# A change to a kernel

A Trainium2 kernel in raw Bass. Each change is traced through the code before it is run; then its result is given, and at the end why.

## The inputs

From the reference program:

~~~python
D_MODEL = 1024
BATCH = 1
SEQ = 256
DEPTH = 1
DEC_BATCH = 1
DEC_SEQ = 1024
PAST_LEN = 128
SSD_D_INNER = 1024
SSD_HEAD_DIM = 64
SSD_N_HEADS = SSD_D_INNER // SSD_HEAD_DIM
SSD_N_GROUPS = 2
SSD_D_STATE = 64
SSD_CONV = 5
SSD_CHUNK = 128
SSD_CONV_DIM = SSD_D_INNER + 2 * SSD_N_GROUPS * SSD_D_STATE
ATTN_HEADS = 8
ATTN_HEAD_DIM = 64
ATTN_V_DIM = 2 * ATTN_HEAD_DIM
ATTN_QK_WIDTH = ATTN_HEADS * 2 * ATTN_HEAD_DIM
ATTN_V_WIDTH = ATTN_HEADS * ATTN_V_DIM
Q_BLOCK = 128
REL_BUCKETS = 32
REL_MAX_DIST = 128
PEER_N_KEYS = 128
PEER_N_EXPERTS = PEER_N_KEYS * PEER_N_KEYS
PEER_HEADS = 8
PEER_D_KEY = 128
PEER_TOPK = 16
PEER_TOKEN_BLOCK = 128
IN_WIDTH = SSD_D_INNER + SSD_CONV_DIM + 2 * SSD_N_HEADS + 2 * ATTN_QK_WIDTH + ATTN_V_WIDTH + 2 * D_MODEL
EPS = 1e-6
kernel_name = "hybrid_ssd_diffattn_peer_encoder"
~~~

The reference program's inputs, by name, type and shape:

~~~text
x_prompt: float32 [1, 256, 1024]
x_sample: float32 [1, 1024, 1024]
rel_bias: float32 [32, 8]
norm1_gain: float32 [1, 1024]
w_in: float32 [1, 1024, 7456]
conv_w: float32 [1, 5, 1, 1280]
conv_b: float32 [1, 1280]
dt_bias_f: float32 [1, 16]
dt_bias_b: float32 [1, 16]
a_log_f: float32 [1, 16]
a_log_b: float32 [1, 16]
d_skip: float32 [1, 16]
ssd_norm_gain: float32 [1, 1024]
w_ssd_proj: float32 [1, 1024, 1024]
q_norm_gain: float32 [1, 64]
k_norm_gain: float32 [1, 64]
lambda_q1: float32 [1, 64]
lambda_k1: float32 [1, 64]
lambda_q2: float32 [1, 64]
lambda_k2: float32 [1, 64]
subln_gain: float32 [1, 128]
w_attn_proj: float32 [1, 1024, 1024]
w_out: float32 [1, 1024, 1024]
norm2_gain: float32 [1, 1024]
peer_w_q: float32 [1, 1024, 1024]
peer_sub_keys: float32 [1, 2, 128, 64]
peer_u: float32 [1, 16384, 1024]
peer_v: float32 [1, 16384, 1024]
~~~

## The kernel

This version passes the check below. Parts that the changes do not touch are left out, as marked.

~~~python
import math
from contextlib import ExitStack
import concourse.bass as bass
from concourse import mybir
F32 = mybir.dt.float32
U32 = mybir.dt.uint32
ALU = mybir.AluOpType
ACT = mybir.ActivationFunctionType
AX = mybir.AxisListType
P = 128
D = 1024
DC = D // P
PROMPT, SAMPLE = 256, 1024
T = PROMPT + SAMPLE
TB = T // P
# ... lines 16 to 18 left out
SSD_HEADS, SSD_HD, STATE = 16, 64, 64
# ... lines 20 to 24 left out
KEYS, TOPK, PHEADS = 128, 16, 8
# ... lines 26 to 34 left out
class Chain:
    def __init__(self, eng, sem, base=0):
        self.eng, self.sem, self.n = eng, sem, base
# ... lines 38 to 40 left out
    def settle(self):
        self.eng.wait_ge(self.sem, self.n)
# ... lines 43 to 57 left out
def constants(nc, ctx):
    c = Consts(nc)
    c.ident = ctx.enter_context(nc.sbuf_tensor("ident", [P, P], F32))
    c.ones = ctx.enter_context(nc.sbuf_tensor("ones", [P, P], F32))
# ... lines 62 to 75 left out
def project(nc, c, x, gain1, w_feat, w_v, conv_w, conv_b, feat, v_tok, dt_tok):
    with ExitStack() as ctx:
        sb = lambda n, s, d=F32: ctx.enter_context(nc.sbuf_tensor(n, s, d))
        sem = c.semaphore
        FR = mybir.dt.float32r
        PASSES = ((0, 0), (0, 1), (1, 0))
        opening = sb("opening", [P, 2 * (PADW + CONVW)])
        x_in = [opening[:, b * D:(b + 1) * D] for b in range(2)]
# ... lines 84 to 98 left out
        turned = [ctx.enter_context(nc.psum_tensor(f"turned{b}", [P, 4, P], F32)) for b in range(2)]
# ... lines 100 to 103 left out
        ms_done, x_scaled, x_turned = sem("p_ms_done"), sem("p_x_scaled"), sem("p_x_turned")
# ... lines 105 to 110 left out
        stored = [c.software_semaphore(f"p_stored{b}") for b in range(2)]
# ... lines 112 to 122 left out
        with nc.Block() as block:
# ... lines 124 to 150 left out
            def _(act):
                def part_hi(piece, b, loads, dst, wide=D):
                    act.wait_ge(raw_in[b], 16 * loads)
                    nc.scalar.activation(dst, raw[b][:, 0:wide], ACT.Copy).then_inc(w_hi, 1)
                def x_part_hi(n):
                    for q in range(2):
                        act.wait_ge(xt_done, 2 * n + q + 1)
                        nc.scalar.activation(xn[0][:, 4 * q:4 * q + 4, n * P:(n + 1) * P], xt[q][:], ACT.Copy).then_inc(x_hi, 1)
                def square(n):
# ... lines 160 to 165 left out
                    nc.scalar.activation(x_sq, x_in[b][:], ACT.Square, accum_out=ms[:, b:b + 1]).then_inc(sq_done, 1)
# ... lines 167 to 242 left out
                for j in range(TB // 2):
                    act.wait_ge(tile_done[0], HALF + j + 1)
                    act.wait_ge(stored[0], (HALF + 2 * j) * 16)
                    nc.scalar.activation(thirds(out[0]), acc[0][:, :, 0:VN], ACT.Copy).then_inc(evacuated[0], 1)
            @block.vector
            def _(dve):
                dve.wait_ge(g1_in, 16)
                def scale_turned(n):
                    for q in range(2):
                        dve.wait_ge(x_turned, n * 2 + q + 1)
# ... lines 253 to 256 left out
                def x_part_lo(n):
                    at = (slice(None), slice(4, 8), slice(n * P, (n + 1) * P))
                    dve.wait_ge(x_hi, 2 * n + 2)
                    nc.vector.tensor_tensor(xn[1][at], xt[1][:], xn[0][at].bitcast(F32), ALU.subtract).then_inc(x_lo[1], 1)
# ... lines 261 to 265 left out
                for n in range(TB):
# ... lines 267 to 272 left out
                    if n >= 2:
                        dve.wait_ge(x_turned, 2 * (n - 1))
                    nc.vector.tensor_scalar(x_nrm[b][:], x_in[b][:], ms[:, b:b + 1], None, ALU.mult).then_inc(x_scaled, 1)
# ... lines 276 to 307 left out
            def _(pe):
# ... lines 309 to 322 left out
                for n in range(TB):
# ... lines 324 to 326 left out
                    for q in range(2):
# ... lines 328 to 331 left out
                        last.then_inc(x_turned, 1)
# ... lines 333 to 360 left out
            def _(pool):
                def part_lo(piece, b, hi, lo, wide=D):
                    pool.wait_ge(w_hi, piece + 1)
                    nc.gpsimd.tensor_tensor(lo, raw[b][:, 0:wide], hi.bitcast(F32), ALU.subtract).then_inc(w_lo, 1)
                def x_part_lo(n):
                    at = (slice(None), slice(0, 4), slice(n * P, (n + 1) * P))
                    pool.wait_ge(x_hi, 2 * n + 1)
                    nc.gpsimd.tensor_tensor(xn[1][at], xt[0][:], xn[0][at].bitcast(F32), ALU.subtract).then_inc(x_lo[0], 1)
# ... lines 369 to 414 left out
def ssd(nc, c, feat, dt_tok, vec32, d_col, gain, yn_feat):
    QUADS, C4 = 4, 4 * SSD_HD
    EB = 4
    steps = []
# ... lines 419 to 421 left out
    NS = len(steps)
# ... lines 423 to 426 left out
    UNITS = TB // 2
    TURNS_AT = {4 + j: (j,) for j in range(UNITS)}
    STEPS_AT = {5: (0,), 6: (1,), 7: (2,), 8: (3,), 9: (4, 5), 10: (6,), 11: (7,)}
    def ahead(table, n):
        q, at = divmod(n, TB)
        return [(q + 1, i) for i in table.get(at, ())] + [(q, i) for i in table.get(at + TB, ()) if q]
    FR = mybir.dt.float32r
    with ExitStack() as ctx:
        sb = lambda n, s, d=F32: ctx.enter_context(nc.sbuf_tensor(n, s, d))
        ps = lambda n, s: ctx.enter_context(nc.psum_tensor(n, s, F32))
        sem = c.semaphore
        upto, since = sb("upto", [P, P]), sb("since", [P, P])
        neg = [sb(f"neg{d}", [P, P], FR) for d in range(2)]
        ident_r = sb("ident_r", [P, P], FR)
        pick_r = sb("pick_r", [P, 2 * TB], FR)
        rows = sb("rows", [P, 4, 512], FR)
        dcol, gcol = sb("dcol", [P, 8]), sb("gcol", [P, 8])
        dt = sb("dt", [P, TB, 32])
        a = sb("a", [P, TB, 32])
        ncs = sb("ncs", [P, 2, TB, 16])
        wst = sb("wst", [P, 2, TB, 16])
        dec = sb("dec", [P, TB, 16])
        over = [sb(f"over{j}", [P, T]) for j in range(2)]
        bT, cT = sb("bT", [P, T]), sb("cT", [P, T])
# ... lines 451 to 453 left out
        xT = [[sb(f"xT{j}", [P, T]) for j in range(2)], [bT, cT]]
        zT = [sb(f"zT{j}", [P, T]) for j in range(2)]
        x_tok = [sb(f"x_tok{b}", [P, TB, C4]) for b in range(2)]
        xw = [[sb(f"xw{j}{d}", [P, C4]) for d in range(2)] for j in range(2)]
        after, before, zero = (t[:, 0:P] for t in (xw[0][0], xw[0][1], xw[1][0]))
        neg_f = [t[:, P:2 * P] for t in (xw[0][0], xw[0][1])]
        pick_f = xw[1][0][:, P:P + 2 * TB]
        spare = x_tok[1].rearrange("p a b -> p (a b)")
        tmp = [spare[:, 320 * j:320 * (j + 1)].rearrange("p (a b) -> p a b", b=32) for j in range(4)]
        acol = spare[:, 1280:1312]
        v32 = spare[:, 1312:1376].rearrange("p (a b) -> p a b", b=32)
        prev = [sb(f"prev{b}", [P, TB, C4]) for b in range(2)]
# ... lines 466 to 478 stand in the diff
        place = {ch: i for i, ch in enumerate(TURN_ORDER)}
        small_in, bc_in = sem("s_small_in"), sem("s_bc_in")
        masks = sem("s_masks")
        dve_a, act_a, pe_a = sem("s_dve_a"), sem("s_act_a"), sem("s_pe_a")
        dup_in = sem("s_dup_in")
# ... lines 484 to 492 stand in the diff
        wst_ready, dve_q = sem("s_wst_ready"), sem("s_dve_q")
        sq_done, sum_done, root_done = sem("s_sq_done"), sem("s_sum_done"), sem("s_root_done")
        norm_done, out_stored, sem_recip = sem("s_norm_done"), sem("s_out_stored"), sem("s_recip_done")
# ... lines 496 to 498 left out
        with nc.Block() as block:
            @block.sync
            def _(sp):
                sp.dma_start(v32[:], vec32.unsqueeze(0).broadcast_to([P, 2, 32])).then_inc(small_in, 16)
                with nc.allow_non_contiguous_dma(reason="32 step sizes of a token"):
                    sp.dma_start(dt[:], dt_tok.rearrange("(c p) n -> p c n", p=P)).then_inc(small_in, 16)
                for j, dst in enumerate((bT, cT)):
                    sp.dma_start(dst[:], feat[row_b + j * P:row_b + (j + 1) * P, :]).then_inc(bc_in, 16)
                sp.dma_start(dcol[:], d_col).then_inc(small_in, 16)
                sp.dma_start(gcol[:], gain).then_inc(small_in, 16)
                def load_x(q):
                    for j in range(2):
                        row = ROW_XBC + (2 * q + j) * P
                        sp.dma_start(xT[q % 2][j][:], feat[row:row + P, :]).then_inc(x_in[q % 2], 16)
# ... lines 513 to 517 left out
                sp.wait_ge(bc_in, 32)
                for g in range(2):
                    for half in range(2):
                        sp.dma_start(cdup[64 * half:64 * half + 64, g, :], cT[64 * g:64 * g + 64, :]).then_inc(dup_in, 16)
                load_z(0)
                sp.wait_ge(act_a, 6 + 2 * TB)
                sp.wait_ge(dup_in, 64)
# ... lines 525 to 537 left out
            def _(pool):
# ... lines 539 to 541 left out
                pool.memset(zero[:], 0.0).then_inc(masks, 1)
                pool.wait_ge(masks, 1)
                sel = lambda out, in_, op, fill, l, k: pool.affine_select(
                    out=out[:], in_=in_[:], compare_op=op, fill=fill, base=0, pattern=[[l, P]], channel_multiplier=k)
                sel(upto, c.ones, ALU.is_ge, 0.0, 1, -1)
                sel(since, c.ones, ALU.is_ge, 0.0, -1, 1)
                sel(after, c.ones, ALU.is_gt, 0.0, -1, 1)
                sel(before, c.ones, ALU.is_gt, 0.0, 1, -1)
                sel(neg_f[0], zero, ALU.is_ge, -1e30, 1, -1)
                sel(neg_f[1], zero, ALU.is_ge, -1e30, -1, 1).then_inc(masks, 1)
                picks = pick_f.rearrange("p (d c) -> p d c", d=2)
                for j in range(2):
# ... lines 554 to 560 stand in the diff
                nc.gpsimd.tensor_copy(pick_r[:], pick_f).then_inc(masks, 1)
                pool.wait_ge(masks, 6)
                pool.wait_ge(wst_ready, 1)
                def weigh(q, k):
                    pool.wait_ge(x_tok_done, q * UNITS + min(k + 1, UNITS))
                    if q * NS + k >= 2:
                        pool.wait_ge(states_done, q * NS + k - 1)
                    for d, ch in enumerate(steps[k]):
                        ins = nc.gpsimd.tensor_tensor(
                            xw[k % 2][d].rearrange("p (h e) -> p h e", h=4), x_tok[q % 2][:, place[ch], :].rearrange("p (h e) -> p h e", h=4),
                            wst[:, d, ch, 4 * q:4 * q + 4].unsqueeze(2).broadcast_to([P, 4, 64]), ALU.mult)
# ... lines 572 to 581 stand in the diff
                act.wait_ge(dve_a, 1)
                nc.scalar.activation(tmp[1][:], tmp[0][:], ACT.Abs).then_inc(act_a, 1)
                act.wait_ge(act_a, 1)
                nc.scalar.activation(tmp[1][:], tmp[1][:], ACT.Exp, scale=-1.0).then_inc(act_a, 1)
                nc.scalar.activation(acol[:], v32[:, 1, :], ACT.Exp).then_inc(act_a, 1)
                act.wait_ge(dve_a, 2)
# ... lines 588 to 593 stand in the diff
                for d in range(2):
                    ins = nc.scalar.activation(dec[64 * d:64 * d + 64].rearrange("p c h -> p (c h)"),
                                               first[4 + d][64 * d:64 * d + 64, 0:160], ACT.Exp)
                ins.then_inc(act_a, 1)
# ... lines 598 to 608 stand in the diff
                        act.wait_ge(y_done, n - EB + 1)
                    nc.scalar.activation(ecs[n % EB].rearrange("p a b -> p (a b)"), plain, ACT.Exp).then_inc(ecs_done, 1)
                def exp_decays(n):
                    q, ch = divmod(n, TB)
                    for d in range(2):
                        act.wait_ge(masked, 2 * n + d + 1)
                        for h in range(4):
                            ins = nc.scalar.activation(e[n % EB][d][:, h, :], ring[(2 * n + d) % 3][:, h * P:(h + 1) * P], ACT.Exp,
                                                       bias=ncs[:, d, ch, 4 * q + h:4 * q + h + 1])
# ... lines 618 to 625 stand in the diff
                    exp_decays(n)
                    for qn, u in ahead(TURNS_AT, n):
                        if qn < QUADS:
                            act.wait_ge(y_done, (qn - 1) * TB)
                            keep_turned(qn, u)
# ... lines 631 to 633 left out
                        act.wait_ge(sum_done, k - 1)
                    nc.scalar.activation(xT[0][k % 2][:], y_all[:, k, :], ACT.Square).then_inc(sq_done, 1)
                for g in range(2):
                    act.wait_ge(root_done, 2 * g + 1)
# ... lines 638 to 673 stand in the diff
                    if q:
                        pe.wait_ge(x_tok_done, q * UNITS + u)
                    bank = turn_bank[u % 2] if q == 0 else turn_bank[0]
                    for i, ch in enumerate(TURN_ORDER[2 * u:2 * u + 2]):
                        for j in range(2):
# ... lines 679 to 699 stand in the diff
                    if q:
                        pe.wait_ge(scanned, q * NS + k)
                    elif k >= 2:
                        pe.wait_ge(scanned, k - 1)
                    bank = state_bank[1] if q else state_bank[0][k % 2]
                    for d, ch in enumerate(steps[k]):
# ... lines 706 to 711 stand in the diff
                        pe.wait_ge(scanned, (q + 1) * NS)
                    pe.wait_ge(m_done, n + 1)
                    pe.wait_ge(ce_done, n + 1)
                    if n >= 2:
                        pe.wait_ge(y_read, n - 1)
                    for h in range(4):
                        o = py[n % 2][64 * (h % 2):64 * (h % 2) + 64, (h // 2) * P:(h // 2 + 1) * P]
# ... lines 719 to 733 stand in the diff
                    for qn, u in ahead(TURNS_AT, n):
                        if qn < QUADS:
                            pe.wait_ge(x_in[qn % 2], 32 * (qn // 2 + 1))
                            turn_x(qn, u)
                    if n >= 3:
                        outputs(n - 3)
                    for qn, k in ahead(STEPS_AT, n):
                        if qn < QUADS:
                            states(qn, k)
# ... lines 743 to 750 left out
            def _(dve):
                pa = Chain(dve, dve_a)
                dve.wait_ge(small_in, 64)
                dq = Chain(dve, dve_q)
                tf = [t[:] for t in tmp]
                nc.vector.tensor_tensor(tf[0], dt[:], v32[:, 0:1, :].broadcast_to([P, TB, 32]), ALU.add).then_inc(dve_a, 1)
                dve.wait_ge(act_a, 2)
                nc.vector.tensor_scalar(tf[2], tf[1], 1.0, None, ALU.add).then_inc(dve_a, 1)
                dve.wait_ge(act_a, 4)
                dq.link(nc.vector.tensor_scalar(tf[2], tf[2], 1.0, None, ALU.subtract))
                dq.link(nc.vector.tensor_scalar(dt[:], tf[2], 0.0, None, ALU.is_equal))
                dq.link(nc.vector.tensor_tensor(tf[2], tf[2], dt[:], ALU.add))
                dq.link(nc.vector.tensor_tensor(tf[3], tf[3], dt[:], ALU.add))
                dq.link(nc.vector.reciprocal(tf[2], tf[2]))
                dq.link(nc.vector.tensor_tensor(tf[3], tf[3], tf[2], ALU.mult))
                dq.link(nc.vector.tensor_tensor(tf[3], tf[3], tf[1], ALU.mult))
                dq.link(nc.vector.tensor_scalar(tf[0], tf[0], 0.0, None, ALU.max))
                dq.link(nc.vector.tensor_tensor(dt[:], tf[3], tf[0], ALU.add))
# ... lines 769 to 785 stand in the diff
                        out=ncs[:, d], in0=first[d][:, 0:160].rearrange("p (c h) -> p c h", h=16),
                        scalar=-1.0, in1=tmp[1][:, :, 16 * d:16 * d + 16], op0=ALU.mult, op1=ALU.add).then_inc(dve_a, 1)
                dve.wait_ge(act_a, 6)
# ... lines 789 to 812 stand in the diff
                        r = slice(64 * d, 64 * d + 64)
                        ins = nc.vector.tensor_tensor(prev[q % 2][r, ch, :], scan_t[r, :], bank[r, :], ALU.add)
                    ins.then_inc(scanned, 1)
                def matrix(n):
                    q, ch = divmod(n, TB)
                    dve.wait_ge(ecs_done, n + 1)
                    nc.vector.tensor_tensor(ecs[n % EB][:], ecs[n % EB][:],
                                            cdup[:, q // 2:q // 2 + 1, ch * P:(ch + 1) * P].broadcast_to([P, 4, P]),
                                            ALU.mult).then_inc(ce_done, 1)
                    m = e[n % EB][0][:]
                    dve.wait_ge(exp_done, 2 * n + 2)
# ... lines 824 to 826 left out
                def add_skip(n):
                    q, ch = divmod(n, TB)
                    dve.wait_ge(y_done, n + 1)
                    for j in range(2):
                        ins = nc.vector.scalar_tensor_tensor(
                            out=y_all[:, 2 * q + j, ch * P:(ch + 1) * P], in0=xT[q % 2][j][:, ch * P:(ch + 1) * P],
                            scalar=dcol[:, 2 * q + j:2 * q + j + 1], in1=py[n % 2][:, j * P:(j + 1) * P],
                            op0=ALU.mult, op1=ALU.add)
                    ins.then_inc(y_read, 1)
                def gate_quad(q):
                    dve.wait_ge(y_read, (q + 1) * TB)
                    dve.wait_ge(z_in, 32 * (q + 1))
                    for j in range(2):
# ... lines 840 to 857 stand in the diff
                        advance(qn, k)
                    if n % TB == 2 and n > TB:
                        gate_quad(n // TB - 1)
                for g in range(2):
                    dve.wait_ge(sum_done, 4 * g + 4)
                    for s, (t0, tn) in enumerate(SPANS):
# ... lines 864 to 872 left out
def attention(nc, c, feat, v_tok, rel_bias, bucket_hot, q_gain, k_gain, lam_vecs, sub_gain, o_feat):
    LEFT = SAMPLE - P
    STRIP = LEFT + SAMPLE
    RT = 2 * SAMPLE
# ... lines 877 to 895 left out
    POOLED = 640
    assert NB % EB == 0 and NG == 3
    with ExitStack() as ctx:
        sb = lambda n, s, d=F32: ctx.enter_context(nc.sbuf_tensor(n, s, d))
        ps = lambda n, s: ctx.enter_context(nc.psum_tensor(n, s, F32))
        sem = c.semaphore
# ... lines 902 to 909 left out
        FR = mybir.dt.float32r
# ... lines 911 to 940 left out
        strip_in = [sem(f"a_strip_in{b}") for b in range(2)]
        pool_c = sem("a_pool_c")
        pre_in, pre_sq, pre_sum = [sem(f"a_pre_in{j}") for j in range(4)], sem("a_pre_sq"), sem("a_pre_sum")
        tab_done, tab_out, lam_step, exp_lam = sem("a_tab_done"), sem("a_tab_out"), sem("a_lam_step"), sem("a_exp_lam")
# ... lines 945 to 951 stand in the diff
        share_done, scaled, part_done = sem("a_share_done"), sem("a_scaled"), sem("a_part_done")
        w_done, w_turned = sem("a_w_done"), sem("a_w_turned")
        tr_done = [sem(f"a_tr_done{b}") for b in range(2)]
        tr_read = [sem(f"a_tr_read{b}") for b in range(2)]
# ... lines 956 to 958 left out
        with nc.Block() as block:
            @block.sync
            def _(sp):
                for dst, src in ((rel[:], rel_bias), (hot, bucket_hot), (qg[:], q_gain), (kg[:], k_gain), (sg_[:], sub_gain)):
                    sp.dma_start(dst, src).then_inc(small_in, 16)
                sp.dma_start(lamv[:], lam_vecs.unsqueeze(0).broadcast_to([P, 4, HD])).then_inc(small_in, 16)
# ... lines 965 to 968 left out
                for h in range(HEADS):
                    if h:
                        sp.wait_ge(spread_read, 6 * h)
# ... lines 972 to 999 left out
            def _(pool):
# ... lines 1001 to 1019 left out
                def pick_head(h):
                    pool.wait_ge(spread, 6 * h)
                    for j in range(2):
                        ins = nc.gpsimd.tensor_copy(pick_st[:, j:j + 1, :], pick[:, h + 8 * j:h + 8 * j + 1, :])
                    ins.then_inc(picked, 1)
# ... lines 1025 to 1036 left out
            def _(act):
# ... lines 1038 to 1050 left out
                nc.scalar.activation(rtab_sb, scf[0:HEADS, :], ACT.Copy).then_inc(tab_copied, 1)
                act.wait_ge(rinv_done, 1)
                nc.scalar.activation(rpart[0][0:ROWS, :], rinv[0:ROWS, :], ACT.Copy).then_inc(rinv_hi, 1)
                def turn_copy(n, h):
                    for u, k, nk in uses[n]:
# ... lines 1056 to 1059 left out
                        nc.scalar.activation(wT[g][:, k:k + nk, col:col + P], tr[u % 2][:, 0:nk, :],
                                             ACT.Copy).then_inc(tr_read[u % 2], 1)
                def keep_output(g, h):
                    q0, qn = groups[g][0], groups[g][1]
                    act.wait_ge(pv_done[g], h + 1)
                    nc.scalar.activation(o_all[:, bass.ds(h, 1), q0:q0 + qn].rearrange("p a t -> p (a t)"),
                                         po[PO[g]][:, 0:qn], ACT.Copy).then_inc(po_read[PO[g]], 1)
# ... lines 1067 to 1072 left out
                def head(h, first=False):
                    for n in range(NB):
# ... lines 1075 to 1080 left out
                        for m in range(2):
                            nc.scalar.activation(e[b][m][:, 0:keys], e[b][m][:, 0:keys], ACT.Exp, bias=nmx[b][:, m:m + 1],
                                                 accum_out=sm[b][:, m:m + 1]).then_inc(exp_done, 1)
# ... lines 1084 to 1111 left out
                nc.scalar.activation(rpart[0][0:ROWS, :], rinv[0:ROWS, :], ACT.Copy).then_inc(rinv_hi, 1)
            @block.tensor
            def _(pe):
# ... lines 1115 to 1128 left out
                def spread_norms(h):
                    pe.wait_ge(picked, h + 1)
# ... lines 1131 to 1133 left out
                    for r in range(6):
                        t0, tn = SPANS[r % 3]
                        if r >= 4:
                            pe.wait_ge(spread_read, 6 * h + r - 3)
                        for j in range(2):
                            rows = slice(32 * (r % 3), 32 * (r % 3) + 32)
                            last = nc.tensor.matmul(sc[:, r % 4, 0:tn], pick_st[rows, r // 3, :], rpart[j][rows, 0:tn],
                                                    start=(j == 0), stop=(j == 1))
                        last.then_inc(spread, 1)
                def scores(n, h):
                    q0, k0, keys = blocks[n][:3]
                    kn = min(512, keys)
                    for s in range(0, keys, 512):
                        for m in range(2):
                            rows = slice(64 * m, 64 * m + 64)
# ... lines 1149 to 1163 left out
                def values(g, h, part=0, parts=1):
                    _, qn, k0, keys = groups[g]
# ... lines 1166 to 1179 left out
                def head(h, first=False, more=True):
                    pe.wait_ge(spread_read, 6 * h + 6)
# ... lines 1182 to 1218 left out
                for r in range(3 * HEADS):
                    t0, tn = SPANS[r % 3]
                    if r >= 4:
                        pe.wait_ge(spread_read, 6 * HEADS + r - 3)
                    for j in range(2):
                        rows = slice(32 * (r % 3), 32 * (r % 3) + 32)
                        last = nc.tensor.matmul(sc[:, r % 4, 0:tn], pick_or[rows, r // 3, :], rpart[j][rows, 0:tn],
                                                start=(j == 0), stop=(j == 1))
                    last.then_inc(spread, 1)
            @block.vector
            def _(dve):
# ... lines 1230 to 1280 left out
                def combine(n, h):
                    b, keys = n % EB, blocks[n][2]
                    before = [j for j in range(n + 1) if blocks[j][2] > POOLED]
# ... lines 1284 to 1288 left out
                def head(h, odd, first=False, more=True):
# ... lines 1290 to 1323 left out
def mix(nc, c, feat, yn_feat, o_feat, w_ssd, w_attn, w_out, wo, mixed):
    FR = mybir.dt.float32r
    PASSES = ((0, 0), (0, 1), (1, 0))
    NT = 2 * DC
    with ExitStack() as ctx:
        sb = lambda n, s, d=F32: ctx.enter_context(nc.sbuf_tensor(n, s, d))
        sem = c.semaphore
# ... lines 1331 to 1347 left out
        with nc.Block() as block:
            @block.sync
            def _(sp):
                def load_piece(k):
                    rows = (yn_feat, o_feat)[k // DC][k % DC * P:(k % DC + 1) * P, :]
# ... lines 1353 to 1465 left out
def route(nc, c, x, wo, gain2, xn, w_q, keys, h_tok, hn_tok, routed, xn2_feat, expert_tok, gate_tok):
# ... lines 1467 to 1470 left out
    with ExitStack() as ctx:
        sb = lambda n, s, d=F32: ctx.enter_context(nc.sbuf_tensor(n, s, d))
        ps = lambda n, s: ctx.enter_context(nc.psum_tensor(n, s, F32))
        sem = c.semaphore
# ... lines 1475 to 1506 left out
        x_in = [sem(f"r_x_in{b}") for b in range(2)]
# ... lines 1508 to 1516 left out
        shift_done, exp_done, turned, kept, stored = (sem(f"r_{n}") for n in ("shift_done", "exp_done", "turned", "kept", "stored"))
        with nc.Block() as block:
# ... lines 1519 to 1549 left out
            def _(pool):
# ... lines 1551 to 1557 left out
                for n in range(TB - 1):
                    pool.wait_ge(marked[1], n + 1)
                    for j, rows in ((0, slice(0, 8)), (1, slice(8, 16))):
                        pool.wait_ge(marked[j], n + 1)
                        h4 = hit[j].rearrange("p (h s) r -> p h s r", h=PHEADS)
# ... lines 1563 to 1576 left out
            def _(act):
# ... lines 1578 to 1612 left out
                def keep_turned(n):
                    act.wait_ge(turned, n + 1)
                    nc.scalar.activation(out[:, :, n * P:(n + 1) * P], turn_ps[:, 0:3, :], ACT.Copy).then_inc(kept, 1)
# ... lines 1616 to 1717 left out
            def _(dve):
# ... lines 1719 to 1743 left out
                def block_of(n, more):
# ... lines 1745 to 1752 left out
                    def settle():
                        dve.wait_ge(dve_q, n * PER + links[0])
                        beat()
# ... lines 1756 to 1832 left out
                def fold_last(j):
                    n, rows = TB - 1, slice(8 * j, 8 * j + 8)
                    dve.wait_ge(marked[j], n + 1)
                    h4 = hit[j].rearrange("p (h s) r -> p h s r", h=PHEADS)
# ... lines 1837 to 1854 left out
def spread_gates(nc, c, routed, routed_stored, gates):
# ... lines 1856 to 1864 left out
    with ExitStack() as ctx:
        sb = lambda n, s, d=F32: ctx.enter_context(nc.sbuf_tensor(n, s, d))
        sem = c.semaphore
# ... lines 1868 to 1872 left out
        first = [sb(f"g_first{b}", [P, GRP, KEYS]) for b in range(RING)]
# ... lines 1874 to 1885 left out
        stored = [c.software_semaphore(f"g_stored{b}") for b in range(2)]
# ... lines 1887 to 2010 left out
def experts(nc, c, xs, xn2_feat, h_tok, hn_tok, gates, gates_stored, gain2_row, expert_tok, gate_tok, u_exp, v_exp, u_rows, y):
    FR = mybir.dt.float32r
# ... lines 2013 to 2017 left out
    HELD = 4
    ORING = 4
    OT, RT = 2 * DB, 2 * (DB - 1)
# ... lines 2021 to 2025 left out
    ring = lambda t: t if t < 2 * HELD else t - 2
    bank = lambda t, odd: (RT * odd + ring(t)) % ORING
    assert 2 * RT % ORING == 0 and RB % GB == 0 and TURN % 2 == 0
    with ExitStack() as ctx:
        sb = lambda n, s, d=F32: ctx.enter_context(nc.sbuf_tensor(n, s, d))
        ps = lambda n, s: ctx.enter_context(nc.psum_tensor(n, s, F32))
        sem = c.semaphore
# ... lines 2033 to 2048 left out
        x_in = [sem(f"e_x_in{k}") for k in range(DC)]
# ... lines 2050 to 2063 left out
        with nc.Block() as block:
# ... lines 2065 to 2189 left out
            def _(pe):
# ... lines 2191 to 2201 left out
                def second_product(p, t, odd, first, last):
                    blk, half = t // 2, t % 2
# ... lines 2204 to 2221 left out
                def quarter(p, q, odd, tiles, chunks, first, last=False):
# ... lines 2223 to 2229 left out
                    for n, (back, t) in enumerate(tiles):
                        upto = done + chunks[n]
# ... lines 2232 to 2399 left out
def encoder_block(nc, a, y):
# ... lines 2401 to 2409 left out
    with ExitStack() as ctx:
        expert_tok = ctx.enter_context(nc.sbuf_tensor("expert_tok", [P, GB, KEYS], U32))
        gate_tok = ctx.enter_context(nc.sbuf_tensor("gate_tok", [P, GB, KEYS], F32))
        with ExitStack() as front:
# ... lines 2414 to 2421 left out
            with nc.sbuf_tensor("xn2", [P, DC, T], F32) as xn2, nc.sbuf_tensor("wo", [P, DC, D], F32) as wo:
# ... lines 2423 to 2432 left out
def rows(w):
# ... lines 2434 to 2438 left out
    first = (0, 1, 2, 3, 4, 5, 6, 7, 8, 12, 16, 23, 32, 46, 64, 91)
# ... lines 2440 to 2488 left out
    got = np.asarray(run_bass_kernel_spmd(nc, [arrays], core_ids=[0]).results[0]["out_y"])
    return got[:PROMPT].reshape(given["x_prompt"].shape), got[PROMPT:].reshape(given["x_sample"].shape)
~~~

## The check

Each version is built for the chip and then run in the instruction-level simulator with its race detector on. The run must end, and the outputs must be finite and agree with the reference within bounds. A version can fail by a data race, a semaphore race, a deadlock, NaN or inf, wrong values, a read of memory that it has not written, or a refusal by the build. The simulator fills memory that was never written with NaN and refuses most reads of bytes that still belong to an earlier tile.

## Change 1, to the kernel above

~~~diff
--- before.py
+++ after.py
@@ -466,13 +466,13 @@
         scan_t = sb("scan_t", [P, C4])
         e_all = sb("e_all", [P, 2 * EB, 4, P])
         e = [[e_all[:, 2 * b + d] for d in range(2)] for b in range(EB)]
-        a_set = e_all.rearrange("p (d q) h m -> p d (q h) m", d=2)
+        cs_set = e_all[:, 0:4].rearrange("p q h m -> p (q h) m")
         ecs = [sb(f"ecs{b}", [P, 4, P]) for b in range(EB)]
         y_all = sb("y_all", [P, 8, T])
         seg = ps("seg", [P, 4, 512])
         turn_bank = [ps(f"turn_bank{b}", [P, 512]) for b in range(2)]
         py = [ps(f"py{b}", [P, 512]) for b in range(2)]
-        state_bank = [t[:, 0:C4] for t in py], turn_bank[1][:, 0:C4]
+        state_bank = [t[:, 0:C4] for t in turn_bank], turn_bank[1][:, 0:C4]
         first = [seg[:, j, :] for j in range(4)] + [t[:] for t in turn_bank]
         ring = [seg[:, j, :] for j in range(3)]
         plain = seg[:, 3, :]
@@ -484,9 +484,10 @@
         x_in, z_in = [sem(f"s_x_in{j}") for j in range(2)], sem("s_z_in")
         quad_done = sem("s_quad_done")
         x_turned, x_tok_done = sem("s_x_turned"), sem("s_x_tok_done")
+        decayed = sem("s_decayed")
         xw_done, states_done, scanned = sem("s_xw_done"), sem("s_states_done"), sem("s_scanned")
         masked, exp_done = sem("s_masked"), sem("s_exp_done")
-        a_spread, row_sums = sem("s_a_spread"), sem("s_row_sums")
+        cs_spread, row_sums = sem("s_cs_spread"), sem("s_row_sums")
         row_hi, row_lo = sem("s_row_hi"), sem("s_row_lo")
         cs_done, ecs_done, ce_done = sem("s_cs_done"), sem("s_ecs_done"), sem("s_ce_done")
         m_done, y_done, y_read = sem("s_m_done"), sem("s_y_done"), sem("s_y_read")
@@ -554,7 +555,7 @@
                     pool.affine_select(out=picks, in_=picks, compare_op=ALU.not_equal, fill=1.0, base=-64 * j,
                                        pattern=[[-32, 2], [-1, TB]], channel_multiplier=1).then_inc(masks, 1)
                     pool.wait_ge(masks, 3 + j)
-                pool.memset(e_all[:], 0.0).then_inc(masks, 1)
+                pool.memset(e_all[:, 0:4], 0.0).then_inc(masks, 1)
                 for d in range(2):
                     nc.gpsimd.tensor_copy(neg[d][:], neg_f[d])
                 nc.gpsimd.tensor_copy(ident_r[:], c.ident[:])
@@ -572,10 +573,19 @@
                     ins.then_inc(xw_done, 1)
                 for k in range(NS):
                     weigh(0, k)
+                def decay(q, k):
+                    pool.wait_ge(scanned, q * NS + k)
+                    for d, ch in enumerate(steps[k]):
+                        r = slice(64 * d, 64 * d + 64)
+                        ins = nc.gpsimd.tensor_tensor(
+                            scan_t[r, :].rearrange("p (h e) -> p h e", h=4), prev[q % 2][r, ch, :].rearrange("p (h e) -> p h e", h=4),
+                            dec[r, ch, 4 * q:4 * q + 4].unsqueeze(2).broadcast_to([64, 4, 64]), ALU.mult)
+                    ins.then_inc(decayed, 1)
                 for n in range(LAST):
                     for qn, k in ahead(STEPS_AT, n):
                         if qn < QUADS:
                             weigh(qn, k)
+                            decay(qn, k)
             @block.scalar
             def _(act):
                 act.wait_ge(small_in, 64)
@@ -588,6 +598,13 @@
                 nc.scalar.activation(tmp[3][:], tmp[2][:], ACT.Ln).then_inc(act_a, 1)
                 act.wait_ge(dve_a, 3)
                 nc.scalar.activation(tmp[1][:], tmp[2][:], ACT.Ln).then_inc(act_a, 1)
+                def keep_turned(q, u):
+                    act.wait_ge(x_turned, q * UNITS + u + 1)
+                    bank = turn_bank[u % 2] if q == 0 else turn_bank[0]
+                    nc.scalar.activation(x_tok[q % 2][:, 2 * u:2 * u + 2, :].rearrange("p a b -> p (a b)"), bank[:],
+                                         ACT.Copy).then_inc(x_tok_done, 1)
+                for u in range(UNITS):
+                    keep_turned(0, u)
                 act.wait_ge(pe_a, TB + 6)
                 for d in range(2):
                     nc.scalar.activation(wst_f[:, d, :], first[2 + d][:, 0:160], ACT.Exp)
@@ -598,11 +615,6 @@
                 for k in range(2 * TB):
                     act.wait_ge(pe_a, TB + 6 + k + 1)
                     nc.scalar.activation(cbT[:, k // TB, k % TB, :], py[k % 2][:, 0:P], ACT.Copy).then_inc(act_a, 1)
-                def keep_turned(q, u):
-                    act.wait_ge(x_turned, q * UNITS + u + 1)
-                    bank = turn_bank[u % 2] if q == 0 else turn_bank[0]
-                    nc.scalar.activation(x_tok[q % 2][:, 2 * u:2 * u + 2, :].rearrange("p a b -> p (a b)"), bank[:],
-                                         ACT.Copy).then_inc(x_tok_done, 1)
                 def exp_sums(n):
                     act.wait_ge(cs_done, n + 1)
                     if n >= EB:
@@ -618,8 +630,6 @@
                         ins.then_inc(exp_done, 1)
                 act.wait_ge(row_sums, 1)
                 nc.scalar.activation(rows[:], seg[:], ACT.Copy).then_inc(row_hi, 1)
-                for u in range(UNITS):
-                    keep_turned(0, u)
                 for n in range(LAST):
                     q, at = divmod(n, TB)
                     exp_sums(n)
@@ -638,36 +648,6 @@
                     nc.scalar.activation(zT[g][:], zT[g][:], ACT.Sqrt).then_inc(root_done, 1)
             @block.tensor
             def _(pe):
-                pe.wait_ge(bc_in, 32)
-                for ch in range(TB):
-                    if ch >= 2:
-                        pe.wait_ge(dve_a, 3 + ch - 1)
-                    nc.tensor.transpose(py[ch % 2][:, 0:P], bT[:, ch * P:(ch + 1) * P], c.ident[:]).then_inc(pe_a, 1)
-                pe.wait_ge(masks, 2)
-                pe.wait_ge(dve_a, 3 + TB)
-                for bank, m, d in zip(first, (upto, since, after, before, c.ones, c.ones), (0, 1, 0, 1, 0, 1)):
-                    nc.tensor.matmul(bank[:, 0:160], m[:],
-                                     a[:, :, 16 * d:16 * d + 16], start=True, stop=True).then_inc(pe_a, 1)
-                for k in range(2 * TB):
-                    g, ch = k // TB, k % TB
-                    half = slice(64 * g, 64 * g + 64)
-                    if k >= 2:
-                        pe.wait_ge(act_a, 6 + k - 1)
-                    nc.tensor.matmul(py[k % 2][:, 0:P], bT[half, ch * P:(ch + 1) * P], cT[half, ch * P:(ch + 1) * P],
-                                     start=True, stop=True).then_inc(pe_a, 1)
-                    if k == 1:
-                        pe.wait_ge(a_spread, 1)
-                        pe.wait_ge(dve_a, 3 + TB + 2)
-                        pe.wait_ge(act_a, 6)
-                    if 1 <= k <= 16:
-                        head = k - 1
-                        for d, m in enumerate((upto, since)):
-                            last = nc.tensor.matmul(seg[:, head // 4, head % 4 * P:(head % 4 + 1) * P], a_set[:, d, head, :], m[:],
-                                                    start=(d == 0), stop=(d == 1))
-                        if head == 15:
-                            last.then_inc(row_sums, 1)
-                pe.wait_ge(act_a, 6 + 2 * TB)
-                pe.wait_ge(dve_a, 3 + TB + 3)
                 def turn_x(q, u):
                     if q == 0 and u >= 2:
                         pe.wait_ge(x_tok_done, u - 1)
@@ -679,21 +659,6 @@
                             last = nc.tensor.transpose(bank[:, (2 * i + j) * P:(2 * i + j + 1) * P],
                                                        xT[q % 2][j][:, ch * P:(ch + 1) * P], c.ident[:])
                     last.then_inc(x_turned, 1)
-                def cumulate(n):
-                    q, ch = divmod(n, TB)
-                    if n:
-                        pe.wait_ge(ecs_done, n)
-                    nc.tensor.matmul(plain[0:64, :], pick_r[:, ch:ch + 1].broadcast_to([P, 64]), rows[:, q, :], start=True, stop=True)
-                    nc.tensor.matmul(plain[64:P, :], pick_r[:, TB + ch:TB + ch + 1].bitcast(F32).broadcast_to([P, 64]),
-                                     rows[:, q, :].bitcast(F32), start=True, stop=True).then_inc(cs_done, 1)
-                    for d in range(2):
-                        at = 2 * n + d
-                        if at >= 3:
-                            pe.wait_ge(exp_done, at - 2)
-                        one = pick_r[:, d * TB + ch:d * TB + ch + 1]
-                        nc.tensor.matmul(ring[at % 3], one.broadcast_to([P, P]), rows[:, q, :], start=True, stop=False)
-                        nc.tensor.matmul(ring[at % 3].rearrange("p (a b) -> p a b", a=4), ident_r[:],
-                                         neg[d][:].unsqueeze(1).broadcast_to([P, 4, P]), start=False, stop=True).then_inc(masked, 1)
                 def states(q, k):
                     g = q // 2
                     pe.wait_ge(xw_done, q * NS + k + 1)
@@ -706,6 +671,54 @@
                         last = nc.tensor.matmul(bank[64 * d:64 * d + 64, :], b_tok[:, ch, 64 * g:64 * g + 64], xw[k % 2][d][:],
                                                 start=True, stop=True)
                     last.then_inc(states_done, 1)
+                pe.wait_ge(x_in[0], 32)
+                for u in range(UNITS):
+                    turn_x(0, u)
+                pe.wait_ge(bc_in, 32)
+                for ch in range(TB):
+                    if ch >= 2:
+                        pe.wait_ge(dve_a, 3 + ch - 1)
+                    nc.tensor.transpose(py[ch % 2][:, 0:P], bT[:, ch * P:(ch + 1) * P], c.ident[:]).then_inc(pe_a, 1)
+                pe.wait_ge(masks, 2)
+                pe.wait_ge(dve_a, 3 + TB)
+                pe.wait_ge(x_tok_done, UNITS)
+                for bank, m, d in zip(first, (upto, since, after, before, c.ones, c.ones), (0, 1, 0, 1, 0, 1)):
+                    nc.tensor.matmul(bank[:, 0:160], m[:],
+                                     a[:, :, 16 * d:16 * d + 16], start=True, stop=True).then_inc(pe_a, 1)
+                for k in range(2 * TB):
+                    g, ch = k // TB, k % TB
+                    half = slice(64 * g, 64 * g + 64)
+                    if k >= 2:
+                        pe.wait_ge(act_a, 6 + k - 1)
+                    nc.tensor.matmul(py[k % 2][:, 0:P], bT[half, ch * P:(ch + 1) * P], cT[half, ch * P:(ch + 1) * P],
+                                     start=True, stop=True).then_inc(pe_a, 1)
+                    if k == 1:
+                        pe.wait_ge(cs_spread, 1)
+                        pe.wait_ge(dve_a, 3 + TB + 2)
+                        pe.wait_ge(act_a, 6)
+                    if 1 <= k <= 16:
+                        head = k - 1
+                        last = nc.tensor.transpose(seg[:, head // 4, head % 4 * P:(head % 4 + 1) * P], cs_set[:, head, :], c.ident[:])
+                        if head == 15:
+                            last.then_inc(row_sums, 1)
+                    if k >= 4 and k % 2 == 0:
+                        states(0, (k - 4) // 2)
+                pe.wait_ge(act_a, 6 + 2 * TB)
+                pe.wait_ge(dve_a, 3 + TB + 3)
+                def cumulate(n):
+                    q, ch = divmod(n, TB)
+                    if n:
+                        pe.wait_ge(ecs_done, n)
+                    both = pick_r.rearrange("p (d c) -> p d c", d=2)[:, :, ch:ch + 1].broadcast_to([P, 2, 64])
+                    nc.tensor.matmul(plain, both, rows[:, q, :], start=True, stop=True).then_inc(cs_done, 1)
+                    for d in range(2):
+                        at = 2 * n + d
+                        if at >= 3:
+                            pe.wait_ge(exp_done, at - 2)
+                        one = pick_r[:, d * TB + ch:d * TB + ch + 1]
+                        nc.tensor.matmul(ring[at % 3], one.broadcast_to([P, P]), rows[:, q, :], start=True, stop=False)
+                        nc.tensor.matmul(ring[at % 3].rearrange("p (a b) -> p a b", a=4), ident_r[:],
+                                         neg[d][:].unsqueeze(1).broadcast_to([P, 4, P]), start=False, stop=True).then_inc(masked, 1)
                 def outputs(n):
                     q, ch = divmod(n, TB)
                     if ch == 0:
@@ -719,15 +732,10 @@
                         nc.tensor.matmul(o, x_tok[q % 2][:, place[ch], h * 64:(h + 1) * 64], e[n % EB][0][:, h, :], start=True, stop=False)
                         last = nc.tensor.matmul(o, prev[q % 2][:, ch, h * 64:(h + 1) * 64], ecs[n % EB][:, h, :], start=False, stop=True)
                     last.then_inc(y_done, 1)
-                pe.wait_ge(x_in[0], 32)
-                for u in range(UNITS):
-                    turn_x(0, u)
                 pe.wait_ge(masks, 6)
                 pe.wait_ge(row_lo, 1)
                 for n in range(2):
                     cumulate(n)
-                for k in range(NS):
-                    states(0, k)
                 for n in range(2, LAST + 3):
                     if n < LAST:
                         cumulate(n)
@@ -769,17 +777,16 @@
                 dq.link(nc.vector.tensor_tensor(a[:], dt[:], acol[:].unsqueeze(1).broadcast_to([P, TB, 32]), ALU.mult))
                 nc.vector.tensor_scalar(tf[2], dt[:], 2e-38, None, ALU.max)
                 nc.vector.tensor_scalar(a[:], a[:], -1.0, None, ALU.mult).then_inc(dve_a, 1)
-                dve.wait_ge(masks, 5)
-                dve.wait_ge(dve_a, 3)
-                for d in range(2):
-                    for j in range(2):
-                        ins = nc.vector.tensor_copy(a_set[:, d, :, 64 * j + 32 * d:64 * j + 32 * d + TB],
-                                                    a[:, :, 16 * d:16 * d + 16].rearrange("p c h -> p h c"))
-                ins.then_inc(a_spread, 1)
                 for ch in range(TB):
                     dve.wait_ge(pe_a, ch + 1)
                     nc.vector.tensor_copy(b_tok[:, ch, :], py[ch % 2][:, 0:P]).then_inc(dve_a, 1)
                 dve.wait_ge(pe_a, TB + 2)
+                dve.wait_ge(masks, 5)
+                for d in range(2):
+                    for j in range(2):
+                        ins = nc.vector.tensor_copy(cs_set[:, :, 64 * j + 32 * d:64 * j + 32 * d + TB],
+                                                    first[d][:, 0:160].rearrange("p (c h) -> p h c", h=16))
+                ins.then_inc(cs_spread, 1)
                 dve.wait_ge(act_a, 5)
                 for d in range(2):
                     nc.vector.scalar_tensor_tensor(
@@ -789,24 +796,23 @@
                 for d in range(2):
                     ins = nc.vector.tensor_tensor(wst[:, d], wst[:, d], dt[:, :, 16 * d:16 * d + 16], ALU.mult)
                 ins.then_inc(dve_a, 1)
-                dve.wait_ge(row_hi, 1)
-                nc.vector.tensor_tensor(rows[64:P], seg[64:P], rows[64:P].bitcast(F32), ALU.subtract).then_inc(row_lo, 1)
-                dve.wait_ge(dup_in, 64)
-                dve.wait_ge(act_a, 6 + 2 * TB)
                 pa.n = 3 + TB + 3
                 pa.settle()
                 dve.nop().then_inc(wst_ready, 1)
                 h4 = lambda ap: ap.rearrange("p (h e) -> p h e", h=4)
-                def decay(q, k):
-                    if q * NS + k:
-                        dve.wait_ge(scanned, q * NS + k)
+                def decay_first(k):
+                    if k:
+                        dve.wait_ge(scanned, k)
                     for d, ch in enumerate(steps[k]):
                         r = slice(64 * d, 64 * d + 64)
-                        ins = nc.vector.tensor_tensor(h4(scan_t[r, :]), h4(prev[q % 2][r, ch, :]),
-                                                      dec[r, ch, 4 * q:4 * q + 4].unsqueeze(2).broadcast_to([64, 4, 64]), ALU.mult)
+                        ins = nc.vector.tensor_tensor(h4(scan_t[r, :]), h4(prev[0][r, ch, :]),
+                                                      dec[r, ch, 0:4].unsqueeze(2).broadcast_to([64, 4, 64]), ALU.mult)
                     dq.step(ins)
                 def advance(q, k):
-                    dq.settle()
+                    if q:
+                        dve.wait_ge(decayed, (q - 1) * NS + k + 1)
+                    else:
+                        dq.settle()
                     dve.wait_ge(states_done, q * NS + k + 1)
                     bank = state_bank[1] if q else state_bank[0][k % 2]
                     for d, ch in enumerate((steps[k][0] + 1, steps[k][1] - 1)):
@@ -840,18 +846,18 @@
                         ins = nc.vector.tensor_tensor(y_all[:, 2 * q + j, :], y_all[:, 2 * q + j, :], zT[j][:], ALU.mult)
                     ins.then_inc(quad_done, 1)
                 for k in range(NS):
-                    decay(0, k)
+                    decay_first(k)
                     advance(0, k)
+                dve.wait_ge(row_hi, 1)
+                nc.vector.tensor_tensor(rows[64:P], seg[64:P], rows[64:P].bitcast(F32), ALU.subtract).then_inc(row_lo, 1)
+                dve.wait_ge(dup_in, 64)
+                dve.wait_ge(act_a, 6 + 2 * TB)
                 for n in range(LAST + 3):
                     scans = [(qn, k) for qn, k in ahead(STEPS_AT, n) if qn < QUADS]
-                    for qn, k in scans[:1]:
-                        decay(qn, k)
                     for qn, k in scans[:1]:
                         advance(qn, k)
                     if 0 < n <= LAST:
                         matrix(n - 1)
-                    for qn, k in scans[1:]:
-                        decay(qn, k)
                     if n >= 3:
                         add_skip(n - 3)
                     for qn, k in scans[1:]:
@@ -945,7 +951,7 @@
         tab_copied = sem("a_tab_copied")
         root_in, root_done, rinv_done = sem("a_root_in"), sem("a_root_done"), sem("a_rinv_done")
         rinv_hi, rinv_lo = sem("a_rinv_hi"), sem("a_rinv_lo")
-        picked, spread, spread_read = sem("a_picked"), sem("a_spread"), sem("a_spread_read")
+        picked, spread, spread_read = sem("a_picked"), sem("cs_spread"), sem("cs_spread_read")
         sc_done = [sem(f"a_sc_done{m}") for m in range(2)]
         sc_read = [sem(f"a_sc_read{m}") for m in range(2)]
         nmx_done, exp_done, dve_q = sem("a_nmx_done"), sem("a_exp_done"), sem("a_dve_q")
~~~

### Trace

1. The hunks in order.
 - The SSD stage's `a_set` over all of `e_all` becomes `cs_set` over slots 0 to 3. `state_bank[0]` moves from `py` to `turn_bank`.
 - A semaphore `decayed` appears. `a_spread` becomes `cs_spread`.
 - Pool clears only `e_all[:, 0:4]`. It gains `decay(q, k)` for quads 1 to 3, writing `scan_t`.
 - ACT runs `keep_turned(0, u)` before the decay exponentials.
 - PE turns x first, transposes `cs_set` into `seg`, and runs `states(0, ·)` inside the `k` loop. The two `plain` matmuls become one.
 - DVE fills `cs_set` from `first[d]`, runs the quad-0 scan before `row_lo`, and drops its later `decay`.
 - The attention stage renames two semaphores.

2. Are the values in `seg` unchanged? Formerly `a_set` as stationary operand and `upto` as moving operand gave, at row m and column t, the sum over k of `a[k,m]*upto[k,t]`. Now `first[d]` holds the sum over k of `upto[k,t]*a[k,(c h)]` at row t. It is copied to column `64j+32d+c` of head h and transposed. Row `64j+32d+c` of `seg` therefore gets the same sum. `cs_set` has shape [P, 16, P], and its unfilled columns are zero from the memset that brings `masks` to 5. DVE waits for that value before copying.

3. Can PE overwrite `first[0]`, which is `seg[:, 0]`, before its readers finish? The first transpose is at k = 1, head 0. It follows `pe.wait_ge(cs_spread, 1)`, `dve_a >= 3+TB+2` (both `ncs` reads) and `act_a >= 6` (the reads of `first[2..5]`). When DVE copies after `pe_a >= TB+2`, PE may be writing banks 2, 3 or the turn banks, never `seg` 0 or 1. These accesses are ordered.

4. Turn banks at the start. PE turns units 0 to 4; unit 2 waits `x_tok_done >= 1`, and unit 4 waits for 3. Matmuls into `first[4]` and `first[5]` come after `pe.wait_ge(x_tok_done, UNITS)`, hence after ACT has read both banks. ACT reaches `keep_turned` after `dve_a >= 3`, which DVE signals without needing PE. `x_tok[0]` is written here, while `tmp`, `acol` and `v32` live in `x_tok[1]`. PE now depends early on `x_in[0]`. The call of `load_x(0)` is in lines left out; the printed `sp` lines add no wait on PE before `bc_in`.

5. Does `states(0, k)` inside the loop deadlock? With TB = 10, k = 4, 6, ..., 18 gives steps 0 to 7. `STEPS_AT` names steps 0 to 7, so all eight are issued. `states(0,0)` needs `xw_done >= 1`; Pool needs `masks >= 6`, `x_tok_done >= 1` and `wst_ready`. DVE raises `wst_ready` after `dve_a = 16`, which needs `act_a >= 6` and hence `pe_a >= 16`. PE issued those six matmuls before the loop, and DVE's preceding waits are `masks` 5 and `act_a` 5. At k = 8, `states(0,2)` waits `scanned >= 1`. DVE's `advance(0,0)` needs only `states_done >= 1` from k = 4 and its own decay. At k = 18, `scanned >= 6` needs `advance(0,5)`, fed at k = 14. Pool's `weigh(0,7)` waits `states_done >= 6`, also from k = 14. No wait points forward.

6. ACT meanwhile copies `cbT`, each copy waiting only for its own matmul, then waits `row_sums`, raised at k = 16. DVE waits `row_hi` only after the quad-0 scan, which does not need it. The moved `dup_in` and `act_a >= 26` waits still precede every `matrix`. PE waits `row_lo` before touching `seg` again, so the delayed subtraction reads intact banks.

7. The new state banks. `states(0,0)` writes `turn_bank[0]` at k = 4, after the k = 1 wait for `act_a >= 6`, which covers ACT's `dec` reads. Alternating reuse waits `scanned >= k-1`, so `advance(0,k-2)` has read the bank. Later, `turn_x(1,0)` at n = 4 writes `turn_bank[0]` with only `x_tok_done >= 5` named there. Could the read by `advance(0,6)` be open? `outputs(0)`, issued at n = 3, already waited `scanned >= 8`, so that read has ended. `states(1,0)` waits `scanned >= 8` too.

8. Pool's `weigh` overwrites `xw`, which holds `after`, `before`, `zero` and the pick scratch. `wst_ready` implies `pe_a >= 16`, so the matmuls on `after` and `before` are done; `masks >= 6` covers Pool's copies. These readers are closed despite the earlier scan.

9. Pool's `decay(1,0)` waits `scanned >= 8`: quad 0's final read of `scan_t` is over. It raises `decayed` to 1, and `advance(1,0)` waits `(1-1)*8+0+1 = 1`. Step (2,3) waits 12 and the last, (3,7), waits 24, equal to the number of `decay` calls. Each next write waits for the prior advance through `scanned`. At n = 9 Pool runs weigh 4, decay 4, weigh 5, decay 5. The last waits `scanned >= 13`, from `advance(1,4)`, whose inputs are decay 4 and `states(1,4)`; neither needs decay 5. Operands are SBUF only, at partition 0 or 64, matching the Trainium skill's bar on GPSIMD touching PSUM. `dec` is ordered through `wst_ready`. The initial zeros of `prev` are in lines left out; the reads of `prev` now made by Pool follow Pool's own waits on `masks` and `scanned`.

10. The single `plain` matmul. `both` is [P, 2, 64], 128 stationary columns with zero step inside each half. The first 64 outputs pick row `32*0+c`, the rest row `32+c`, each summing the high half and the low half at +64. This equals the two former matmuls, with float32r picks of one and `rows` already float32r. One `cs_done` increment remains. The Trainium skill describes an operand as a start address with step/count pairs, so a two-level column pattern is expressible; the output is one 512-column bank.

11. Smaller places. The uncleared `e_all[:, 4:8]` is written by `exp_decays` before `matrix` reads it. Slots 0 to 3 are overwritten only after `row_sums`. `py` carries no state now, and `outputs` starts after `act_a >= 26`. The names `cs_spread` and `s_cs_spread` differ, so the rename in attention collides with nothing printed.

12. Weighing: the riskiest access is the early write of quad-0 states into turn banks shared with `dec` sums and later turns. It is closed by `pe.wait_ge(act_a, 6)` and `pe.wait_ge(scanned, (q + 1) * NS)`. The remaining doubt lies in the builder's view of the three-level stationary pattern and in left-out aliases. The forecast is a pass.

Verdict before the run: it passes the check (chance of passing: 85 in 100).

### Result

The version was refused by the build.

~~~text
AssertionError: matmul: the stationary operand (lhsT) lowers to [[20, 128], [10, 2], [0, 64]], which must be a [K, M] pattern with exactly one free dimension (got 3 dims including the partition dim); slice or rearrange lhsT so its free dims merge (the compiler back end: "RHS AP can only have one free dimension")
  line 2423, in encoder_block: ssd(nc, c, feat, dt_tok, a["vec32"], a["d_col"], a["ssd_gain"], yn_feat)
  line 649, in ssd: @block.tensor
  line 738, in _: cumulate(n)
  line 713, in cumulate: nc.tensor.matmul(plain, both, rows[:, q, :], start=True, stop=True).then_inc(cs_done, 1)
~~~

## Trying a fix

The message refuses the stationary operand of `cumulate`: it lowers to [[20, 128], [10, 2], [0, 64]]. The pair 20, 128 is the partition dim of `pick_r`, whose row has 2 * TB = 20 elements. The pair 10, 2 steps from direction 0 to direction 1, and 0, 64 repeats each pick. The line that builds `both` therefore gives two free dims; steps 10 and 0 cannot merge, so no slice or reshape of `pick_r` makes them one. Step 10 rightly derives the columns but accepts their two-level pattern. A repair must give each matmul one free dim. The two half-height matmuls do so with patterns [0, 64]. A materialised table of picks would need SBUF whose room is not printed. The other printed stationary operands of this stage, among them `one.broadcast_to`, `cs_set[:, head, :]` and the slices of `b_tok`, `x_tok` and `prev`, have one free dim.

~~~diff
--- before.py
+++ after.py
@@ -710,6 +710,7 @@
                     if n:
                         pe.wait_ge(ecs_done, n)
-                    both = pick_r.rearrange("p (d c) -> p d c", d=2)[:, :, ch:ch + 1].broadcast_to([P, 2, 64])
-                    nc.tensor.matmul(plain, both, rows[:, q, :], start=True, stop=True).then_inc(cs_done, 1)
+                    nc.tensor.matmul(plain[0:64, :], pick_r[:, ch:ch + 1].broadcast_to([P, 64]), rows[:, q, :], start=True, stop=True)
+                    nc.tensor.matmul(plain[64:P, :], pick_r[:, TB + ch:TB + ch + 1].bitcast(F32).broadcast_to([P, 64]),
+                                     rows[:, q, :].bitcast(F32), start=True, stop=True).then_inc(cs_done, 1)
                     for d in range(2):
                         at = 2 * n + d
~~~

Both matmuls have one free stationary dim and the forms that the passing version used, float32r for the lower half and F32 for the upper. They write disjoint quadrants of `plain`, and one increment of `cs_done` follows the second, so every count stays. No storage is added. The remaining risk is a fault that the refusal hid: the early scan, Pool's `decay`, or the shared turn banks. Their waits recount cleanly, so a pass is likely. Chance of passing: 86 in 100.

The patched version failed with a data race.

~~~text
RaceCondition: Serialization hazard (Pool instruction with Q7 core 4 reading SBUF partitions 64-79 then Pool instruction with Q7 core 0 reading SBUF partitions 64-79): the earlier instruction is Pool instruction #188 and engine Pool is only synchronized with Pool instructions through #186 when the current instruction issues; two Q7 cores both reading, or both writing, the same 16 SBUF partitions at the same time can corrupt data and hang the Pool engine (seen on trn2 hardware). Make the Pool engine wait for the earlier instruction's completion before it issues the current one.
Earlier instruction:
I-2442 :  PL TensorTensor out=[dt.float32@xw01_set:[[256, 128], [1, 256]]] in=[dt.float32@x_tok1_set+256:[[2560, 128], [1, 256]], dt.float32@wst_set+180:[[320, 128], [1, 4], [0, 64]]] op=AluOpType.mult  update:S[s_xw_done]++1
Current instruction:
[cut]
~~~

### A second try, on top of the first

The first fault is gone and another that it hid now shows. Pool #188 writes `xw01` from `x_tok1`, with `wst` at 180 = 160 + 16 + 4: the d = 1 multiply of a `weigh` of quad 1, spanning 128 partitions, so core 4 reads 64-79. The current instruction is cut; core 0 on 64-79 fits `decay` with d = 1, whose operands start at partition 64. The line `decay(qn, k)` added behind `weigh(qn, k)` set this off. `decay` waits for `scanned`, never for Pool's own multiplies, and Pool is synchronised only through #186. The converse slip is printed too: the next `weigh` waits for `states_done`, not for the preceding decay. A repair supplies both waits on Pool's completions: `xw_done` at q * NS + k + 1 before a decay, `decayed` at (q - 1) * NS + k before a weigh.

~~~diff
--- before.py
+++ after.py
@@ -564,4 +564,6 @@
                 pool.wait_ge(wst_ready, 1)
                 def weigh(q, k):
+                    if (q - 1) * NS + k > 0:
+                        pool.wait_ge(decayed, (q - 1) * NS + k)
                     pool.wait_ge(x_tok_done, q * UNITS + min(k + 1, UNITS))
                     if q * NS + k >= 2:
@@ -575,4 +577,5 @@
                     weigh(0, k)
                 def decay(q, k):
+                    pool.wait_ge(xw_done, q * NS + k + 1)
                     pool.wait_ge(scanned, q * NS + k)
                     for d, ch in enumerate(steps[k]):
~~~

Each switch between full-height multiplies and those starting at partition 64 now waits for Pool's last completion. The two multiplies inside one `decay` use the same cores on disjoint partitions. Both counts are raised by instructions Pool has already issued, so neither wait can deadlock, and quad 0 skips the first since (0 - 1) * 8 + k is negative. A further hidden fault, such as a left-out alias or a collision in the turn banks, remains possible but less likely than a pass. Chance of passing: 86 in 100.

The patched version passed the check.

The run confirms that the build accepts the restored matmuls and that both waits together satisfy the race detector; the patched version was not run on a chip. This cures both faults. The `decayed` wait in `weigh` was not tested alone. The first forecast's "Their waits recount cleanly" is false: no wait held `decay` behind Pool's `weigh`. Given up are the single `plain` matmul and Pool's overlap between `weigh` and `decay`, including the d = 0 multiply, which keeps its cores.

## Why change 1 failed

For a plain matmul (no `perf_mode=DoubleRow`), as here, the builder takes a stationary operand only if it lowers to [K, M] with one free dimension, a rule that comes from the message. Before the change, each matmul of `cumulate` into `plain` used one pick column broadcast with step 0, which leaves one free dimension, and the output was split into two halves.

The second fault has its own rule, given in the race message: two Pool instructions in which different Q7 cores read, or write, the same 16 partitions need a wait between them. The cores are counted from the start partition of the operand, so a full-height multiply and one that starts at partition 64 give the same partitions to different cores. Before the change `decay` ran on DVE and the multiplies in `weigh` all started at partition 0, so each core kept its partitions.

On a chip. The build refuses this version, so no program exists and nothing reaches a chip.

The trace in hindsight. Step 10 went wrong. It reached the right operand, "`both` is [P, 2, 64], 128 stationary columns with zero step inside each half", and got its values right. It then took legality from the Trainium skill's SBUF page, which describes a compute operand in general as a start address with step/count pairs. The general form was stretched to the narrower role of a stationary operand. The printed code hinted at the limit: the stationary operands before the change, such as `a_set[:, d, head, :]` and `one.broadcast_to([P, P])`, reduce to one free dimension, while the two-level broadcast of `neg[d]` stands only on the moving side.

Step 9 missed the second fault. It noted "at partition 0 or 64" and used that only to rule out PSUM. It checked `decay` against DVE and PE, but not against the `weigh` calls that Pool issues just before and after it.

Step 12 named the doubt about the stationary pattern but ranked it below a pass. The ordering in steps 3, 5 and 7 holds.

To carry over. When a change merges two matmuls by giving the stationary operand a rearranged and broadcast view, write out its step and count pairs and check that the free dimensions merge into one. A multi-level pattern on the moving side does not show that the stationary side may have one. When work moves to Pool, compare the start partitions of neighbouring Pool instructions, and look for a wait on Pool's own completion wherever different cores meet the same partitions.
